# A change to a kernel

A Trainium2 kernel in Tile. Each change is traced through the code before it is run; then its result is given, and at the end why.

## The inputs

From the reference program:

~~~python
D_MODEL = 1024
BATCH = 1
SEQ = 256
DEPTH = 2
SGU_CHUNK = 128
SGU_GROUPS = 4
SGU_WIDTH = 512
SGU_GROUP_W = SGU_WIDTH // SGU_GROUPS
SSM_WIDTH = 512
SSM_GROUP = 16
SSM_GROUPS = SSM_WIDTH // SSM_GROUP
SSM_STATE = 64
DT_MIN = 0.001
DT_MAX = 0.1
ATT_HEADS = 8
HEAD_DIM = 64
ATT_WIDTH = ATT_HEADS * HEAD_DIM
MOBA_BLOCK = 256
MOBA_TOPK = 3
Q_CHUNK = 128
N_BRANCH = 3
IN_COLS = 2 * SGU_WIDTH + SSM_WIDTH + 3 * ATT_WIDTH + N_BRANCH * D_MODEL
D_FF = -(-8 * D_MODEL // (3 * 256)) * 256
DN_ALPHA = (2 * DEPTH) ** 0.25
DN_BETA = (8 * DEPTH) ** -0.25
LN_EPS = 1e-5
NEG_INF = -1e30
kernel_name = "gated_hybrid_gmlp_s5_moba_deepnorm"
~~~

The reference program's inputs, by name, type and shape:

~~~text
x: float32 [1, 256, 1024]
w_in: float32 [2, 1024, 6144]
sgu_ln_g: float32 [2, 512]
sgu_ln_b: float32 [2, 512]
sgu_w: float32 [2, 4, 128, 128]
sgu_b: float32 [2, 4, 128]
ssm_lambda_re: float32 [2, 32, 64]
ssm_lambda_im: float32 [2, 32, 64]
ssm_log_dt: float32 [2, 32]
ssm_b_re: float32 [2, 32, 64, 16]
ssm_b_im: float32 [2, 32, 64, 16]
ssm_c_re: float32 [2, 32, 16, 64]
ssm_c_im: float32 [2, 32, 16, 64]
ssm_d: float32 [2, 512]
glu_w: float32 [2, 512, 512]
glu_b: float32 [2, 512]
w_branch_a: float32 [2, 512, 1024]
w_branch_b: float32 [2, 512, 1024]
w_branch_c: float32 [2, 512, 1024]
w_out: float32 [2, 1024, 1024]
ln1_g: float32 [2, 1024]
ln1_b: float32 [2, 1024]
ffn_w1: float32 [2, 1024, 2816]
ffn_w3: float32 [2, 1024, 2816]
ffn_w2: float32 [2, 2816, 1024]
ln2_g: float32 [2, 1024]
ln2_b: float32 [2, 1024]
~~~

## The kernel

This version passes the check below. Parts that the changes do not touch are left out, as marked.

~~~python
import math
from contextlib import ExitStack
import concourse.bass as bass
import concourse.tile as tile
from concourse import mybir
from concourse._compat import with_exitstack
from concourse.masks import make_identity
F32 = mybir.dt.float32
F32R = mybir.dt.float32r
I32 = mybir.dt.int32
AF = mybir.ActivationFunctionType
OP = mybir.AluOpType
AX = mybir.AxisListType
P = 128
D = 1024
S = 256
DEPTH = 2
KD = D // P
FFT = 22
ALPHA = (2 * DEPTH) ** 0.25
EPS = 1e-5
GC = 0.044715
GS = math.sqrt(2.0 / math.pi)
BIG = 2.56e32
RAW, NSP, LOOK = 4, 6, 4
SSM_AT, SSM_STEP = (12.5, 8.5), (2.35, 2.6)
ATT_AT, ATT_STEP = 16.5, 2.3
W2_STEP = (3, 2, 2, 2, 2, 2, 2, 2, 1)
def on_pool(i):
    l, i = divmod(i, NPC)
    if l == 0 and i < 9:
        return i % 2 == 0 and i >= 2
    return i in ON_POOL
ON_POOL = (0, 1, 2, 3, 72, 73, 74, 75)
def piece_plan():
    plan = []
    plan += [("in_as", 2560, q) for q in range(4)]
    plan += [("in_ws", 1024 + P * m, 0) for m in range(4)]
    plan += [("in_ws", 2048 + P * m, 0) for m in range(4)]
    plan += [("in_ws", 1536 + P * m, 0) for m in range(4)]
    plan += [("in_as", 512, q) for q in range(4)]
    plan += [("in_ws", P * m, 0) for m in range(4)]
    for b in (0, 2):
        for c in range(2):
            plan += [("in_as", 3072 + b * D + 512 * c, q) for q in range(4)]
            plan += [("br" + "abc"[b], 512 * c, q) for q in range(2)]
    plan += [("in_as", 3072 + D + 512 * c, q) for c in range(2) for q in range(4)]
    plan += [("glu", m, 0) for m in range(2)]
    plan += [("brb", 512 * c, q) for c in range(2) for q in range(2)]
    plan += [("out", 512 * c, q) for c in range(2) for q in range(4)]
    plan += [("w1as", 0, q) for q in range(4)] + [("w3as", 0, q) for q in range(4)]
    done = 0
    for i in range(9):
        m = 4 + 2 * i
        plan += [("w1", m, 0), ("w1", m + 1, 0), ("w3", m, 0), ("w3", m + 1, 0)]
        plan += [("w2", kk, 0) for kk in range(done, done + W2_STEP[i])]
        done += W2_STEP[i]
    plan += [("w2", kk, 0) for kk in range(done, FFT)]
    return plan
PLAN = piece_plan()
NPC = len(PLAN)
class Weights:
    def __init__(self, nc, pool, wts):
        self.nc, self.pool, self.wts = nc, pool, wts
        self.n = DEPTH * NPC
        self.raw, self.split = {}, {}
        self.nr = self.ns = self.at = self.fin = 0
    def load(self, upto):
        while self.nr < min(upto, self.n):
            t = self.pool.tile([P, 1024], F32, tag="raw", name=f"raw{self.nr}", bufs=RAW)
            self.nc.sync.dma_start(t, self.wts[self.nr])
            self.raw[self.nr] = t
            self.nr += 1
    def advance(self):
        nc = self.nc
        while self.ns < min(self.at + LOOK, self.fin + NSP, self.n):
            i = self.ns
            self.load(i + 1)
            t = self.raw.pop(i)
            hi = self.pool.tile([P, 1024], F32R, tag="whi", name=f"whi{i}", bufs=NSP)
            lo = self.pool.tile([P, 1024], F32R, tag="wlo", name=f"wlo{i}", bufs=NSP)
            nc.scalar.activation(hi, t, AF.Copy)
            eng = nc.gpsimd if on_pool(i) else nc.vector
            eng.tensor_tensor(lo, t, hi.bitcast(F32), OP.subtract)
            self.split[i] = (hi, lo)
            self.ns += 1
            self.load(i + 1 + RAW)
    def get(self, what):
        assert PLAN[self.at % NPC][0] == what, (PLAN[self.at % NPC], what)
        self.at += 1
        self.advance()
        return self.split.pop(self.at - 1)
    def finish(self):
        self.fin += 1
        self.advance()
class Flow:
    def __init__(self):
        self.pos, self.n, self.events = 0.0, 0, []
    def at(self, t, f):
        self.events.append((t, self.n, f))
        self.n += 1
    def after(self, d, f):
        self.at(self.pos + d, f)
    def tick(self, d=0.5):
        self.pos += d
        while True:
            due = [e for e in self.events if e[0] <= self.pos + 1e-9]
            if not due:
                return
            e = min(due, key=lambda e: e[:2])
            self.events.remove(e)
            e[2]()
@with_exitstack
def tile_hybrid_trunk(ctx: ExitStack, tc: tile.TileContext, x, xt, wts, prm, sbc, sgw, sgb, lng, sgl, out):
    nc = tc.nc
    V, A, G, T_ = nc.vector, nc.scalar, nc.gpsimd, nc.tensor
    cp = ctx.enter_context(tc.tile_pool(name="cp", bufs=1))
    wp = ctx.enter_context(tc.tile_pool(name="wp", bufs=1))
    sp = ctx.enter_context(tc.tile_pool(name="sp", bufs=1))
    psum = ctx.enter_context(tc.tile_pool(name="psum", bufs=1, space=bass.MemoryType.PSUM))
    ctx.enter_context(tc.manual_schedule())
    def work(tag, shape=(P, 512), name=None, bufs=2):
        return sp.tile(list(shape), F32, tag=tag, name=name or tag, bufs=bufs)
    turn = {}
    def bank(group, name):
        n = turn.get(group, 0)
        turn[group] = n + 1
        return psum.tile([P, 512], F32, tag=f"b{group[n % len(group)]}", name=name)
    MAIN, PV, BU, SC, PY, PT, TR = (0, 1, 2), (3,), (4,), (5,), (6,), (7,), (4, 5)
    ACC, FF, TRF = (0, 1, 2, 3), (4, 5, 6, 7), (6, 7)
    W = Weights(nc, wp, wts)
    fl = Flow()
    tick, after = fl.tick, fl.after
    prs = cp.tile([P, 56 * DEPTH], F32, name="prs")
    xT = cp.tile([P, 2, KD, S], F32R, name="xT")
    xres = [cp.tile([P, D], F32, name=f"xres{t}") for t in range(2)]
    ident = cp.tile([P, P], F32, name="ident")
    dist = cp.tile([P, 384], F32, name="dist")
    mhalf = cp.tile([P, 1], F32, name="mhalf")
    cpad = cp.tile([P, 2, 16, 32], F32, name="cpad")
    xtmp = [wp.tile([P, 1024], F32, tag="raw", name=f"xt{i}", bufs=RAW) for i in range(2)]
    nc.sync.dma_start(xtmp[0], xt[0])
    W.load(1)
    nc.sync.dma_start(prs, prm)
    nc.sync.dma_start(xtmp[1], xt[1])
    W.load(2)
    def split_x(src, t, k0, n=4):
        hi = xT[:, 0, k0:k0 + n, t * P:(t + 1) * P]
        A.activation(hi, src, AF.Copy)
        V.tensor_tensor(xT[:, 1, k0:k0 + n, t * P:(t + 1) * P], src, hi.bitcast(F32), OP.subtract)
    def x_first(t):
        for h in range(2):
            split_x(xtmp[t].rearrange("p (k s) -> p k s", k=8)[:, 4 * h:4 * h + 4, :], t, 4 * h)
    x_first(0)
    W.at = -2
    W.advance()
    x_first(1)
    W.at = 0
    for t in range(2):
        nc.sync.dma_start(xres[t], x[t])
    make_identity(nc, ident)
    G.iota(dist[:, 0:128], pattern=[[-1, 128]], base=0, channel_multiplier=1, allow_small_or_imprecise_dtypes=True)
    G.iota(dist[:, 128:384], pattern=[[-1, 256]], base=128, channel_multiplier=1, allow_small_or_imprecise_dtypes=True)
    G.affine_select(dist[:, 0:128], dist[:, 0:128], pattern=[[-1, 128]], compare_op=OP.is_ge, fill=BIG,
                    base=0, channel_multiplier=1)
    G.affine_select(dist[:, 128:384], dist[:, 128:384], pattern=[[-1, 256]], compare_op=OP.is_ge, fill=BIG,
                    base=128, channel_multiplier=1)
    G.memset(mhalf, -0.5)
    G.memset(cpad, 0.0)
    NS = DEPTH * 16
    par = {n: cp.tile([P, NS], F32, name="par_" + n) for n in ("r", "c", "s", "cr", "ci")}
    d_half = cp.tile([P, 4 * DEPTH], F32, name="d_half")
    gb_half = cp.tile([P, 4 * DEPTH], F32, name="gb_half")
    ops = []
    def ssm_params():
        lre, lim, ldt = prs[:, 0:NS], prs[:, NS:2 * NS], prs[:, 2 * NS:3 * NS]
        scr = work("gq", name="scr", bufs=3)
        free = [scr[:, NS * i:NS * i + NS] for i in range(512 // NS)]
        def ts(o, i, s1, op0, s2=None, op1=None):
            if s2 is None:
                ops.append(lambda: V.tensor_scalar(o, i, s1, None, op0))
            else:
                ops.append(lambda: V.tensor_scalar(o, i, s1, s2, op0, op1))
        def tt(*a):
            ops.append(lambda: V.tensor_tensor(*a))
        def stt(*a):
            ops.append(lambda: V.scalar_tensor_tensor(*a))
# ... lines 188 to 190 left out
        def horner(o, z, cs):
            ts(o, z, cs[0], OP.mult)
            for c in cs[1:]:
                stt(o, o, c, z, OP.add, OP.mult)
        def exp_parts(z):
            ts(ta, z, 89.0, OP.min, -104.0, OP.max)
            ts(tb, ta, 1.0 / math.log(2.0), OP.mult, magic, OP.add)
            ts(tb, tb, magic, OP.subtract)
            stt(ta, tb, -0.693359375, ta, OP.mult, OP.add)
            stt(ta, tb, 2.12194440e-4, ta, OP.mult, OP.add)
            horner(em, ta, [1.0 / math.factorial(k) for k in range(8, 0, -1)])
            ts(tb, tb, 128.0, OP.min, -127.0, OP.max)
            ts(ti, tb, 127.0, OP.add, 8388608.0, OP.mult)
            return ti.bitcast(F32)
# ... lines 205 to 244 left out
    def run_ops(n):
        for f in ops[:n]:
            f()
        del ops[:n]
    def mm(o, l, r, start, stop):
        T_.matmul(o, l, r, start=start, stop=stop, skip_group_check=True)
    def mm3(o, wh, wl, ah, al, start, stop, w_moves):
        prods = ((wh, ah), (wh, al), (wl, ah))
        for n, (w, a) in enumerate(prods):
            l, r = (a, w) if w_moves else (w, a)
            mm(o, l, r, start and n == 0, stop and n == 2)
    def act_stationary(what, lhs, ktiles, evac, order="kt", mid=None, group=None, name="pa"):
        npc = ktiles // 2
        outs = [None, None]
        pcs = []
        def go(q, t):
            if q == 0:
                outs[t] = bank(group or MAIN, f"{name}{t}")
            h, l = pcs[q]
            for kk in range(2):
                k = 2 * q + kk
                mm3(outs[t], h[:, 512 * kk:512 * kk + 512], l[:, 512 * kk:512 * kk + 512],
                    lhs(0, k, t), lhs(1, k, t), k == 0, k == ktiles - 1, True)
            if q == npc - 1:
                after(1.0, lambda: evac(t, outs[t]))
        if order == "kt":
            for q in range(npc):
                pcs.append(W.get(what))
                go(q, 0)
                tick()
                go(q, 1)
                W.finish()
                tick()
        else:
            for q in range(npc):
                pcs.append(W.get(what))
                if q == npc - 1 and mid:
                    mid()
                go(q, 0)
                tick()
            for q in range(npc):
                go(q, 1)
                W.finish()
                tick()
    def x_lhs(part, k, t):
        return xT[:, part, k, t * P:(t + 1) * P]
    def w_stationary(what, o):
        h, l = W.get(what)
        for k in range(KD):
            mm3(o, h[:, P * k:P * k + P], l[:, P * k:P * k + P], xT[:, 0, k, :], xT[:, 1, k, :],
                k == 0, k == KD - 1, False)
            if k == 3:
                tick()
        W.finish()
        tick()
    def ws_pair(what, name, group=None):
        b = bank(group or MAIN, name).rearrange("p (m s) -> p m s", m=2)
        for m in range(2):
            w_stationary(what, b[:, m, :])
        return b
    def gelu2(o, src, half=False, then=None, d=0.5):
        shp = list(src.shape)
        q = work("gq", name="gq", bufs=3)[:, :math.prod(shp[1:])]
        if len(shp) == 3:
            q = q.rearrange("p (a b) -> p a b", a=shp[1])
        A.activation(q, src, AF.Square, scale=math.sqrt(GC * (4 if half else 1)))
        def f1():
            V.scalar_tensor_tensor(q, q, 1.0, src, OP.add, OP.mult)
            A.activation(q, q, AF.Tanh, scale=GS * (2 if half else 1))
            after(d, f2)
        def f2():
            V.scalar_tensor_tensor(o, q, 1.0, src, OP.add, OP.mult)
            if then:
                after(d, then)
        after(d, f1)
    def rstd_of(st, eps):
        mv = sp.tile([P, 2], F32, tag="mv", name="mv", bufs=2)
        V.bn_aggr(mv, st)
        ve = sp.tile([P, 1], F32, tag="ve", name="ve", bufs=2)
        G.tensor_scalar(ve, mv[:, 1:2], eps, None, OP.add)
        rs = sp.tile([P, 1], F32, tag="rs", name="rs", bufs=2)
        G.tensor_tensor(rs, ve, mhalf, OP.pow)
        return mv[:, 0:1], rs
    lns = {}
    def ln_half(t, h, ps):
        c = slice(512 * h, 512 * h + 512)
        if h == 0:
            lns[t] = sp.tile([P, 2, 6], F32, tag="bst", name="bst", bufs=2)
        V.scalar_tensor_tensor(xres[t][:, c], xres[t][:, c], ALPHA, ps, OP.mult, OP.add)
        V.bn_stats(lns[t][:, h, :], xres[t][:, c])
    def ln_fin(t, gb, last):
        y = xres[t]
        mu, rs = rstd_of(lns.pop(t), EPS)
        for h in range(2):
            c = slice(512 * h, 512 * h + 512)
            V.scalar_tensor_tensor(y[:, c], y[:, c], mu, gb[0][:, c], OP.subtract, OP.mult)
            V.scalar_tensor_tensor(y[:, c], y[:, c], rs, gb[1][:, c], OP.mult, OP.add)
            if last:
                nc.sync.dma_start(out[t * P:(t + 1) * P, c], y[:, c])
    def tr4(src, group, name):
        b = bank(group, name).rearrange("p (k s) -> p k s", k=4)
        for k in range(4):
            T_.transpose(b[:, k, :], src[:, P * k:P * k + P], ident)
        return b
    def x_transpose(t, h, group):
        b = tr4(xres[t][:, 512 * h:512 * h + 512], group, "xtp")
        split_x(b, t, 4 * h)
    def split(hi, lo, src, scale=None):
        if scale is None:
            A.activation(hi, src, AF.Copy)
            V.tensor_tensor(lo, src, hi.bitcast(F32), OP.subtract)
        else:
            A.activation(hi, src, AF.Copy, scale=scale)
            V.scalar_tensor_tensor(lo, src, scale, hi.bitcast(F32), OP.mult, OP.subtract)
    def bcast(dst, src, n):
        nc.sync.dma_start(dst, bass.AP(tensor=src.tensor, offset=src.offset, ap=[[0, P], [1, n]]))
    def br_tiles(name):
        return [sp.tile([P, 4, S], F32R, tag="br" + s, name=name + s, bufs=2) for s in "hl"]
    def ssm_load(l):
        bst = work("tg", name="bst", bufs=4).rearrange("p (c i h) -> p c i h", c=2, i=16)
        nc.sync.dma_start(bst.rearrange("p c i h -> p (c i h)"), sbc[l, 0])
        cst = work("tg", name="cst", bufs=4).rearrange("p (c i h) -> p c i h", c=2, i=16)
        nc.sync.dma_start(cst.rearrange("p c i h -> p (c i h)"), sbc[l, 1])
        return bst, cst
    def ssm_bbar(l, bst, cst):
        bb = sp.tile([P, 2, 16, 32], F32, tag="qT", name="bb")
        G.memset(bb, 0.0)
        bq = work("gq", (P, 2, 16, 16), name="bq", bufs=3)
        lc = slice(16 * l, 16 * l + 16)
        bc = {n: par[n][:, lc].unsqueeze(2).to_broadcast([P, 16, 16]) for n in ("cr", "ci")}
        for c in range(2):
            G.tensor_tensor(bq[:, 0], bst[:, 0], bc["cr" if c == 0 else "ci"], OP.mult)
            G.tensor_tensor(bq[:, 1], bst[:, 1], bc["ci" if c == 0 else "cr"], OP.mult)
            for q in range(2):
                pr = slice(64 * q, 64 * q + 64)
                G.tensor_tensor(bb[pr, c, :, 16 * q:16 * q + 16], bq[pr, 0], bq[pr, 1],
                                OP.subtract if c == 0 else OP.add)
        for c in range(2):
            for q in range(2):
                G.tensor_scalar(cpad[64 * q:64 * q + 64, c, :, 16 * q:16 * q + 16], cst[64 * q:64 * q + 64, c],
                                0.5 if c == 0 else -0.5, None, OP.mult)
        return bb
    def b_transpose(bb, group):
        bt = [cp.tile([P, 2, 4, P], F32R, tag="bt" + s, name="bt" + s) for s in "hl"]
        for c in range(2):
            b = tr4(bb[:, c].rearrange("p i h -> p (i h)"), group, "btp")
            split(bt[0][:, c], bt[1][:, c], b)
        return bt
    def table_ops(l, tab, tm, E, i0, n):
        todo = []
        jj = slice(i0, i0 + n)
# ... lines 396 to 398 left out
        def step(m, ii, w):
            cm = tab[:, ii, 0:1, m - 1:m].to_broadcast([P, w, 2, m])
            sm = tab[:, ii, 1:2, m - 1:m].to_broadcast([P, w, 2, m])
            nw = tab[:, ii, :, m:2 * m]
            u = tm[:, :w * 2 * m].rearrange("p (i c t) -> p i c t", i=w, c=2)
            E.tensor_tensor(u, tab[:, ii, :, 0:m], sm, OP.mult)
            E.tensor_tensor(nw, tab[:, ii, :, 0:m], cm, OP.mult)
            E.tensor_tensor(nw[:, :, 0], nw[:, :, 0], u[:, :, 1], OP.subtract)
            E.tensor_tensor(nw[:, :, 1], nw[:, :, 1], u[:, :, 0], OP.add)
        m = 1
        while m < P:
            w = min(n, 256 // m)
            for i in range(i0, i0 + n, w):
                todo.append(lambda m=m, i=i, w=w: step(m, slice(i, i + w), w))
            m *= 2
        return todo
    tab = cp.tile([P, 16, 2, P], F32, name="tab")
    prep = {}
    bst0 = ssm_load(0)
    tm0 = [work("gq", name=f"tm{i}", bufs=3) for i in range(2)]
    for i in range(14):
        fl.at(0.5 * i, lambda: run_ops(6))
    def prep0():
        prep["bb"] = ssm_bbar(0, *bst0)
        for f in table_ops(0, tab, tm0[1], G, 8, 8):
            f()
        dv = table_ops(0, tab, tm0[0], V, 0, 8)
        for n in range(0, len(dv), 2):
            after(0.5 + 0.25 * n, lambda n=n: [f() for f in dv[n:n + 2]])
    fl.at(7.0, prep0)
    fl.at(10.0, lambda: prep.update(bt=b_transpose(prep["bb"], TR)))
    late = None
    for l in range(DEPTH):
        turn.clear()
        base = float(l * NPC)
        fl.pos = base
        def at(t, f):
            fl.at(base + t, f)
        sg_g = work("tg", name="sg_g", bufs=4)
        sg_b = work("tg", name="sg_b", bufs=4)
        bcast(sg_g, sgl[l, 0], 512)
        bcast(sg_b, sgl[l, 1], 512)
        wtr = sp.tile([P, 4, P], F32, tag="wtr", name="wtr")
        nc.sync.dma_start(wtr, sgw[l])
        at(2, lambda: G.affine_select(wtr, wtr, pattern=[[0, 4], [1, P]], compare_op=OP.is_ge, fill=0.0,
                                      base=0, channel_multiplier=-1))
        sgbt = sp.tile([P, 4, P], F32, tag="sgbt", name="sgbt")
        bcast(sgbt.rearrange("p g t -> p (g t)"), sgb[l], 512)
        vt = [sp.tile([P, 512], F32, tag=f"vt{t}", name=f"vt{t}") for t in range(2)]
        act_stationary("in_as", x_lhs, KD, lambda t, b: A.activation(vt[t], b, AF.Copy), order="tk", mid=late)
        uT = [sp.tile([P, 4, S], F32R, tag="uT" + s, name="uT" + s) for s in "hl"]
        for m2 in range(2):
            b = ws_pair("in_ws", "pu")
            mc = slice(2 * m2, 2 * m2 + 2)
            after(0.5, lambda b=b, mc=mc: split(uT[0][:, mc, :], uT[1][:, mc, :], b))
        zt = []
        zf = sp.tile([P, 4, S], F32, tag="zf", name="zf")
        ss = {}
        def ssm_bu(i):
            j, r = divmod(i, 4)
            rr = slice(32 * r, 32 * r + 32)
            bt = prep["bt"]
            b = bank(BU, "pbu")
            for c in range(2):
                mm3(b[:, c * S:c * S + S], bt[0][rr, c, j, :], bt[1][rr, c, j, :], uT[0][rr, j, :], uT[1][rr, j, :],
                    True, True, False)
            ss[i] = b.rearrange("p (c h s) -> p c h s", c=2, h=2)
        def cs_of(i):
            return [tab[:, i, c, :].unsqueeze(1).unsqueeze(1).to_broadcast([P, 2, 2, P]) for c in range(2)]
        def ssm_demod(i):
            b, cs = ss[i], cs_of(i)
            a1 = work("sa", (P, 2, 2, P))
            a2 = work("sb", (P, 2, 2, P))
            v = work("sv", (P, 2, 2, P), bufs=1)
            V.tensor_tensor(a1, b, cs[0], OP.mult)
            V.tensor_tensor(a2, b, cs[1], OP.mult)
            G.tensor_tensor(v[:, 0], a1[:, 0], a2[:, 1], OP.add)
            G.tensor_tensor(v[:, 1], a1[:, 1], a2[:, 0], OP.subtract)
            ss[i] = v
        def ssm_scan(i):
            v = ss[i]
            g = work("sg", (P, 2, 2, P), bufs=1)
            rb = par["r"][:, 16 * l + i:16 * l + i + 1].to_broadcast([P, P])
            for c in range(2):
                V.tensor_tensor_scan(g[:, c, 0], rb, v[:, c, 0], 0.0, OP.mult, OP.add)
            ini = sp.tile([P, 2, 2], F32, tag="ini", name="ini", bufs=2)
            e = g[:, :, 0, P - 1]
            V.tensor_scalar(ini[:, 0], e, tab[:, i, 1, P - 1:P], None, OP.mult)
            V.scalar_tensor_tensor(ini[:, 1, 0:1], e[:, 0:1], tab[:, i, 0, P - 1:P], ini[:, 0, 1:2], OP.mult, OP.subtract)
            V.scalar_tensor_tensor(ini[:, 1, 1:2], e[:, 1:2], tab[:, i, 0, P - 1:P], ini[:, 0, 0:1], OP.mult, OP.add)
            for c in range(2):
                V.tensor_tensor_scan(g[:, c, 1], rb, v[:, c, 1], ini[:, 1, c:c + 1], OP.mult, OP.add)
            ss[i] = g
        def ssm_mod(i):
            g, cs = ss[i], cs_of(i)
            a1 = work("sa", (P, 2, 2, P))
            a2 = work("sb", (P, 2, 2, P))
            h = work("sh", (P, 2, 2, P))
            V.tensor_tensor(a1, g, cs[0], OP.mult)
            V.tensor_tensor(a2, g, cs[1], OP.mult)
            G.tensor_tensor(h[:, 0], a1[:, 0], a2[:, 1], OP.subtract)
            G.tensor_tensor(h[:, 1], a1[:, 1], a2[:, 0], OP.add)
            ss[i] = h
        ys = {}
        def ssm_y(i):
            j, r = divmod(i, 4)
            h = ss.pop(i)
            if r == 0:
                ys[j] = bank(PY, "py")
            o = ys[j][32 * r:32 * r + 32, 0:S]
            for c in range(2):
                T_.matmul(o, cpad[:, c, i, :], h[:, c].rearrange("p h s -> p (h s)"), start=c == 0, stop=c == 1,
                          skip_group_check=True, tile_position=(0, 32 * r))
            if r == 3:
                after(0.5, lambda: ssm_z(j))
        def ssm_z(j):
            xh = work("gx", (P, S), bufs=1)
            dd = d_half[:, 4 * l + j:4 * l + j + 1]
            V.scalar_tensor_tensor(xh, uT[0][:, j, :].bitcast(F32), dd, ys[j][:, 0:S], OP.mult, OP.add)
            V.scalar_tensor_tensor(xh, uT[1][:, j, :].bitcast(F32), dd, xh, OP.mult, OP.add)
            gelu2(zf[:, j, :], xh, half=True, then=lambda: fl.at(max(fl.pos, base + 37 + j), lambda: z_split(j)))
        def z_split(j):
            if not zt:
                zt.extend(br_tiles("z"))
            split(zt[0][:, j, :], zt[1][:, j, :], zf[:, j, :])
        for i in range(16):
            t0 = SSM_AT[l] + SSM_STEP[l] * i
            at(t0, lambda i=i: ssm_bu(i))
            at(t0 + 1, lambda i=i: ssm_demod(i))
            at(t0 + 2, lambda i=i: ssm_scan(i))
            at(t0 + 2.5, lambda i=i: ssm_mod(i))
            at(t0 + 4, lambda i=i: ssm_y(i))
        kT = sp.tile([P, 4, S], F32, tag="kT", name="kT")
        qT = None
        for n, sc in enumerate((1.0, 0.125)):
            if n == 1:
                qT = sp.tile([P, 4, S], F32, tag="qT", name="qT")
            for m2 in range(2):
                b = ws_pair("in_ws", "pkq")
                dst = (kT, qT)[n][:, 2 * m2:2 * m2 + 2, :]
# ... lines 539 to 541 left out
        def att_s(h):
            m, o = divmod(h, 2)
            rr = slice(64 * o, 64 * o + 64)
            b = bank(SC, "pss")
            T_.matmul(b[:, 0:128], qT[rr, m, 0:P], kT[rr, m, 0:P], start=True, stop=True, skip_group_check=True)
            T_.matmul(b[:, 128:384], qT[rr, m, P:S], kT[rr, m, :], start=True, stop=True, skip_group_check=True)
            at_s[h] = b
        def att_max(h):
            sc = work("as", (P, 384))
            V.scalar_tensor_tensor(sc, dist, -(2.0 ** -(h + 1)), at_s[h][:, 0:384], OP.mult, OP.add)
            st = sp.tile([P, 3, 2], F32, tag="ast", name="ast", bufs=3)
            seg = [sc[:, 0:128], sc[:, 128:384]]
            for i in range(2):
                V.tensor_reduce(st[:, 0, i:i + 1], seg[i], AX.X, OP.max, negate=True)
            for i in range(2):
                A.activation(seg[i], seg[i], AF.Exp, bias=st[:, 0, i:i + 1], accum_out=st[:, 1, i:i + 1])
            at_s[h] = sc, st, seg
        def att_norm(h):
            sc, st, seg = at_s[h]
            V.reciprocal(st[:, 2], st[:, 1])
            for i in range(2):
                G.tensor_scalar(seg[i], seg[i], st[:, 2, i:i + 1], None, OP.mult)
        def att_t(h):
            sc = at_s.pop(h)[0]
            b = bank(PT, "ppt")
            for i in range(3):
                T_.transpose(b[:, P * i:P * i + P], sc[:, P * i:P * i + P], ident)
            pt = work("at", (P, 384), bufs=1)
            A.activation(pt, b[:, 0:384], AF.Copy)
            at_s[h] = pt
        def att_v(h):
            m, o = divmod(h, 2)
            pt = at_s.pop(h)
            if o == 0:
                at_o[m] = bank(PV, "ppv")
            po = at_o[m][64 * o:64 * o + 64]
            hc = slice(64 * h, 64 * h + 64)
            tp = (0, 64 * o)
            T_.matmul(po[:, 0:256], vt[0][:, hc], pt[:, 0:256], start=True, stop=False, skip_group_check=True,
                      tile_position=tp)
            T_.matmul(po[:, 128:256], vt[1][:, hc], pt[:, 256:384], start=False, stop=True, skip_group_check=True,
                      tile_position=tp)
            if o == 1:
                if not brc:
                    brc.extend(br_tiles("brc"))
                after(0.5, lambda: split(brc[0][:, m, :], brc[1][:, m, :], at_o[m][:, 0:S]))
        for h in range(8):
# ... lines 589 to 592 left out
            at(t0 + 3, lambda h=h: att_t(h))
            at(t0 + 4, lambda h=h: att_v(h))
        vv = sp.tile([P, 2, 512], F32, tag="mrg", name="vv", bufs=2)
        def sg_ln(t):
            y = vv[:, t, :]
            st = sp.tile([P, 2, 6], F32, tag="bst", name="bst", bufs=2)
            V.bn_stats(st[:, 0, :], y)
            mu, rs = rstd_of(st[:, 0:1, :], 4 * EPS)
            V.scalar_tensor_tensor(y, y, mu, sg_g, OP.subtract, OP.mult)
            after(0.5, lambda: V.scalar_tensor_tensor(y, y, rs, sg_b, OP.mult, OP.add))
        act_stationary("in_as", x_lhs, KD, lambda t, b: gelu2(vv[:, t, :], b, then=lambda: sg_ln(t)))
        uu = sp.tile([P, 4, S], F32, tag="mrg", name="uu", bufs=2)
        for m2 in range(2):
            b = ws_pair("in_ws", "psu")
            after(0.5, lambda b=b, m2=m2: gelu2(uu[:, 2 * m2:2 * m2 + 2, :], b))
        bra = br_tiles("bra")
        def sgu_mix(t, d):
            b = bank(PT, "pmx").rearrange("p (g t) -> p g t", g=4)
            for g in range(4):
                T_.matmul(b[:, g, :], vv[:, t, P * g:P * g + P], wtr[:, g, :], start=True, stop=True,
                          skip_group_check=True)
            def f():
                tm = work("gq", (P, 4, P), name="sgm", bufs=3)
                V.tensor_tensor(tm, b, sgbt, OP.add)
                tcs = slice(t * P, t * P + P)
                V.scalar_tensor_tensor(tm, uu[:, :, tcs], 0.5, tm, OP.mult, OP.mult)
                split(bra[0][:, :, tcs], bra[1][:, :, tcs], tm)
            after(d, f)
        at(24.5, lambda: sgu_mix(0, 1.5))
        at(26.5, lambda: sgu_mix(1, 0.5))
        merged = []
        def gates(c):
            tg = [None, None]
            def evac(t, b):
                tg[t] = work("tg", name=f"tg{t}", bufs=4)
                A.activation(tg[t], b, AF.Tanh, scale=0.5)
            act_stationary("in_as", x_lhs, KD, evac, name="pg")
            return tg
        def merge(t, c, tg, ps, first):
            cc = slice(512 * c, 512 * c + 512)
            if first:
                V.scalar_tensor_tensor(merged[t][:, cc], tg, 1.0, ps, OP.add, OP.mult)
            else:
                V.scalar_tensor_tensor(tg, tg, 1.0, ps, OP.add, OP.mult)
                G.tensor_tensor(merged[t][:, cc], merged[t][:, cc], tg, OP.add)
        def br_lhs(br):
            return lambda part, k, t: br[part][:, k, t * P:(t + 1) * P]
        for n, (b, br) in enumerate((("a", bra), ("c", brc))):
            for c in range(2):
                tg = gates(c)
                if n == c == 0:
                    merged = [sp.tile([P, D], F32, tag="mrg", name=f"mg{t}", bufs=2) for t in range(2)]
                act_stationary("br" + b, br_lhs(br), 4,
                               lambda t, ps, c=c, tg=tg, n=n: merge(t, c, tg[t], ps, n == 0), name="pb")
        tgb = [gates(c) for c in range(2)]
        brb = br_tiles("brb")
        def glu_evac(b, m2):
            t = work("gq", (P, 2, S), name="gl", bufs=3)
            for m in range(2):
                mi = 2 * m2 + m
                A.activation(t[:, m], b[:, m], AF.Tanh, scale=0.5, bias=gb_half[:, 4 * l + mi:4 * l + mi + 1])
            mc = slice(2 * m2, 2 * m2 + 2)
            V.scalar_tensor_tensor(t, t, 1.0, zf[:, mc, :], OP.add, OP.mult)
            split(brb[0][:, mc, :], brb[1][:, mc, :], t, 0.5)
        for m2 in range(2):
            h_, l_ = W.get("glu")
            b = bank(MAIN, "pglu").rearrange("p (m s) -> p m s", m=2)
            for m in range(2):
                for k in range(4):
                    c0 = (4 * m + k) * P
                    mm3(b[:, m, :], h_[:, c0:c0 + P], l_[:, c0:c0 + P], zt[0][:, k, :], zt[1][:, k, :],
                        k == 0, k == 3, False)
                if m == 1:
                    W.finish()
                    after(0.5, lambda b=b, m2=m2: glu_evac(b, m2))
                tick()
        def m_transpose(t, h):
            b = tr4(merged[t][:, 512 * h:512 * h + 512], TR, "mtp")
            ks, tcs = slice(4 * h, 4 * h + 4), slice(t * P, t * P + P)
            split(xT[:, 0, ks, tcs], xT[:, 1, ks, tcs], b, 0.5)
        pcs = []
        def branch_b(t, c):
            o = bank(MAIN, f"pbb{t}{c}")
            for q in range(2):
                if t == 0:
# ... lines 678 to 695 left out
        gb1 = []
        def load_gb(gb, n):
            for i in range(2):
                gb.append(sp.tile([P, D], F32, tag="mrg", name=f"ln{n}{i}", bufs=2))
                bcast(gb[i], lng[l, n, i], D)
        def out_mid():
            m_transpose(1, 0)
            m_transpose(1, 1)
            load_gb(gb1, 0)
        act_stationary("out", x_lhs, KD, lambda t, b: ln_half(t, 0, b), order="tk", mid=out_mid, name="po")
        def out_evac(t, b):
            ln_half(t, 1, b)
            ln_fin(t, gb1, False)
        act_stationary("out", x_lhs, KD, out_evac, order="tk", name="po")
        for h in range(2):
            x_transpose(0, h, TRF)
        tick(0.5)
        fl.pos -= 0.5
        turn.clear()
        gb2 = []
        def swi(o, p1, p3, then):
            t = work("sa", name="swt")
            if len(p1.shape) == 3:
                t = t.rearrange("p (a b) -> p a b", a=p1.shape[1])
            A.activation(t, p1, AF.Tanh, scale=0.5)
            def f():
                V.scalar_tensor_tensor(t, t, 1.0, p1, OP.add, OP.mult)
                V.tensor_tensor(o, t, p3, OP.mult)
                after(0.5, then)
            after(0.5, f)
        hT = {}
        h0 = br_tiles("h0")
        for i in range(4):
            hT[i] = (h0, i)
        p1 = {}
        act_stationary("w1as", x_lhs, KD, p1.__setitem__, order="tk", group=FF, name="p1",
                       mid=lambda: [x_transpose(1, h, TRF) for h in range(2)])
        def h_first(t, p3):
            hh = work("sb", name="hh")
            def tr():
                b = tr4(hh, TRF, "htp")
                tcs = slice(t * P, t * P + P)
                after(0.5, lambda: split(h0[0][:, :, tcs], h0[1][:, :, tcs], b, 0.5))
            swi(hh, p1[t], p3, lambda: after(0.5, tr))
        act_stationary("w3as", x_lhs, KD, h_first, order="tk", group=FF, name="p3")
        after(1.0, lambda: load_gb(gb2, 1))
        if l + 1 < DEPTH:
            def prep1():
                bs = ssm_load(l + 1)
                def f():
                    prep["bb"] = ssm_bbar(l + 1, *bs)
                    for f_ in table_ops(l + 1, tab, work("gq", name="tm", bufs=3), G, 0, 16):
                        f_()
                after(2.0, f)
            after(6.0, prep1)
            after(30.0, lambda: prep.update(bt=b_transpose(prep["bb"], TRF)))
        a2 = {}
        def w2_part(kk, t, c, pc):
            if kk == 0:
                a2[t, c] = bank(ACC, f"f{t}{c}")
            tiles, i = hT[kk]
            cs = slice(512 * c, 512 * c + 512)
            mm3(a2[t, c], pc[0][:, cs], pc[1][:, cs], tiles[0][:, i, t * P:(t + 1) * P],
                tiles[1][:, i, t * P:(t + 1) * P], kk == 0, kk == FFT - 1, True)
        done = 0
        for i in range(9):
            pp = [ws_pair(w, "p" + w, FF) for w in ("w1", "w3")]
            if i % 2 == 0:
                hc = br_tiles("hc")
            hh = work("sb", (P, 2, S), name="hh2")
            s = slice(2 * (i % 2), 2 * (i % 2) + 2)
            after(0.5, lambda hh=hh, pp=pp, hc=hc, s=s: swi(
                hh, pp[0], pp[1], lambda: split(hc[0][:, s, :], hc[1][:, s, :], hh, 0.5)))
            for k in range(2):
                hT[4 + 2 * i + k] = (hc, 2 * (i % 2) + k)
            for _ in range(W2_STEP[i]):
                pc = W.get("w2")
                for t in range(2):
                    for c in range(2):
# ... lines 775 to 779 left out
        last = []
        for t in range(2):
            for c in range(2):
                for n, kk in enumerate(range(done, FFT)):
                    if t == c == 0:
                        last.append(W.get("w2"))
                    w2_part(kk, t, c, last[n])
                    if t == c == 1:
                        W.finish()
                    tick(0.25)
                after(0.25, lambda t=t, c=c: ln_half(t, c, a2[t, c]))
            after(0.25, lambda t=t: ln_fin(t, gb2, l == DEPTH - 1))
        if l < DEPTH - 1:
            x_transpose(0, 0, TRF)
            x_transpose(0, 1, TRF)
            late = lambda: [x_transpose(1, h, TR) for h in range(2)]
        tick(1.0)
        fl.pos = base + NPC
    assert not fl.events
_ARGS = ["x", "xt", "wts", "prm", "sbc", "sgw", "sgb", "lng", "sgl"]
def layout(inp):
# ... lines 801 to 809 left out
    def act_st(w, c, q):
        return w[256 * q:256 * q + 256, c:c + 512].reshape(2, P, 512).transpose(1, 0, 2).reshape(P, 1024)
    def w_st(w, c):
        return w[:, c:c + P].reshape(-1, P, P).transpose(1, 0, 2).reshape(P, -1)
# ... lines 814 to 834 left out
    def states(z):
        return z.reshape(DEPTH, 16, P).transpose(2, 0, 1).reshape(P, DEPTH * 16)
    def chans(z):
        return z.reshape(DEPTH, 4, P).transpose(2, 0, 1).reshape(P, DEPTH * 4)
# ... lines 839 to 851 left out
def kernel(**inputs):
# ... lines 853 to 859 left out
    for name in _ARGS:
        v = data[name]
        arrays[f"in_{name}_dram"] = v
        args.append(nc.dram_tensor(f"in_{name}_dram", v.shape, _mybir.dt.from_np(v.dtype), kind="ExternalInput").ap())
    args.append(nc.dram_tensor("out_0_dram", (S, D), _mybir.dt.float32, kind="ExternalOutput").ap())
# ... lines 865 to 869 left out
~~~

## The check

Each version is built for the chip and then run in the instruction-level simulator with its race detector on. The run must end, and the outputs must be finite and agree with the reference within bounds. A version can fail by a data race, a semaphore race, a deadlock, NaN or inf, wrong values, a read of memory that it has not written, or a refusal by the build. The simulator fills memory that was never written with NaN and refuses most reads of bytes that still belong to an earlier tile. Tile gives a tile its slot at its first write; tiles of one tag take their slots in the order in which the code first writes them, while other ready work may be reordered; a deadlock over slots is found when the kernel is built.

## Change 1, to the kernel above

~~~diff
--- before.py
+++ after.py
@@ -22,8 +22,8 @@
 GC = 0.044715
 GS = math.sqrt(2.0 / math.pi)
 BIG = 2.56e32
-RAW, NSP, LOOK = 4, 6, 4
-SSM_AT, SSM_STEP = (12.5, 8.5), (2.35, 2.6)
+RAW, NSP, LOOK = 6, 6, 4
+SSM_AT, SSM_STEP = (12.5, 8.5), (2.25, 2.55)
 ATT_AT, ATT_STEP = 16.5, 2.3
 W2_STEP = (3, 2, 2, 2, 2, 2, 2, 2, 1)
 def on_pool(i):
@@ -44,8 +44,9 @@
         for c in range(2):
             plan += [("in_as", 3072 + b * D + 512 * c, q) for q in range(4)]
             plan += [("br" + "abc"[b], 512 * c, q) for q in range(2)]
-    plan += [("in_as", 3072 + D + 512 * c, q) for c in range(2) for q in range(4)]
+    plan += [("in_as", 3072 + D, q) for q in range(4)] + [("in_as", 3072 + D + 512, q) for q in range(2)]
     plan += [("glu", m, 0) for m in range(2)]
+    plan += [("in_as", 3072 + D + 512, q) for q in range(2, 4)]
     plan += [("brb", 512 * c, q) for c in range(2) for q in range(2)]
     plan += [("out", 512 * c, q) for c in range(2) for q in range(4)]
     plan += [("w1as", 0, q) for q in range(4)] + [("w3as", 0, q) for q in range(4)]
@@ -127,13 +128,13 @@
         turn[group] = n + 1
         return psum.tile([P, 512], F32, tag=f"b{group[n % len(group)]}", name=name)
     MAIN, PV, BU, SC, PY, PT, TR = (0, 1, 2), (3,), (4,), (5,), (6,), (7,), (4, 5)
-    ACC, FF, TRF = (0, 1, 2, 3), (4, 5, 6, 7), (6, 7)
+    ACC, FF, TRF, GL = (0, 1, 2, 3), (4, 5, 6, 7), (6, 7), (5, 7)
     W = Weights(nc, wp, wts)
     fl = Flow()
     tick, after = fl.tick, fl.after
     prs = cp.tile([P, 56 * DEPTH], F32, name="prs")
     xT = cp.tile([P, 2, KD, S], F32R, name="xT")
-    xres = [cp.tile([P, D], F32, name=f"xres{t}") for t in range(2)]
+    xres = [None, None]
     ident = cp.tile([P, P], F32, name="ident")
     dist = cp.tile([P, 384], F32, name="dist")
     mhalf = cp.tile([P, 1], F32, name="mhalf")
@@ -156,8 +157,6 @@
     W.advance()
     x_first(1)
     W.at = 0
-    for t in range(2):
-        nc.sync.dma_start(xres[t], x[t])
     make_identity(nc, ident)
     G.iota(dist[:, 0:128], pattern=[[-1, 128]], base=0, channel_multiplier=1, allow_small_or_imprecise_dtypes=True)
     G.iota(dist[:, 128:384], pattern=[[-1, 256]], base=128, channel_multiplier=1, allow_small_or_imprecise_dtypes=True)
@@ -275,6 +274,8 @@
                 go(q, 1)
                 W.finish()
                 tick()
+                if q == npc // 2 - 1 and mid:
+                    mid()
         else:
             for q in range(npc):
                 pcs.append(W.get(what))
@@ -332,15 +333,15 @@
             lns[t] = sp.tile([P, 2, 6], F32, tag="bst", name="bst", bufs=2)
         V.scalar_tensor_tensor(xres[t][:, c], xres[t][:, c], ALPHA, ps, OP.mult, OP.add)
         V.bn_stats(lns[t][:, h, :], xres[t][:, c])
-    def ln_fin(t, gb, last):
+    def ln_fin(t, gb, store=None):
         y = xres[t]
         mu, rs = rstd_of(lns.pop(t), EPS)
         for h in range(2):
             c = slice(512 * h, 512 * h + 512)
             V.scalar_tensor_tensor(y[:, c], y[:, c], mu, gb[0][:, c], OP.subtract, OP.mult)
             V.scalar_tensor_tensor(y[:, c], y[:, c], rs, gb[1][:, c], OP.mult, OP.add)
-            if last:
-                nc.sync.dma_start(out[t * P:(t + 1) * P, c], y[:, c])
+            if store is not None:
+                nc.sync.dma_start(store[t][:, c], y[:, c])
     def tr4(src, group, name):
         b = bank(group, name).rearrange("p (k s) -> p k s", k=4)
         for k in range(4):
@@ -367,7 +368,7 @@
         nc.sync.dma_start(cst.rearrange("p c i h -> p (c i h)"), sbc[l, 1])
         return bst, cst
     def ssm_bbar(l, bst, cst):
-        bb = sp.tile([P, 2, 16, 32], F32, tag="qT", name="bb")
+        bb = sp.tile([P, 2, 16, 32], F32, tag="zf", name="bb")
         G.memset(bb, 0.0)
         bq = work("gq", (P, 2, 16, 16), name="bq", bufs=3)
         lc = slice(16 * l, 16 * l + 16)
@@ -412,6 +413,9 @@
                 todo.append(lambda m=m, i=i, w=w: step(m, slice(i, i + w), w))
             m *= 2
         return todo
+    dram = ctx.enter_context(tc.tile_pool(name="dram", bufs=1, space=bass.MemoryType.DRAM))
+    keep = [dram.tile([P, D], F32, name=f"keep{t}") for t in range(2)]
+    outs = [out[t * P:(t + 1) * P] for t in range(2)]
     tab = cp.tile([P, 16, 2, P], F32, name="tab")
     prep = {}
     bst0 = ssm_load(0)
@@ -442,7 +446,7 @@
         nc.sync.dma_start(wtr, sgw[l])
         at(2, lambda: G.affine_select(wtr, wtr, pattern=[[0, 4], [1, P]], compare_op=OP.is_ge, fill=0.0,
                                       base=0, channel_multiplier=-1))
-        sgbt = sp.tile([P, 4, P], F32, tag="sgbt", name="sgbt")
+        sgbt = work("tg", (P, 4, P), name="sgbt", bufs=4)
         bcast(sgbt.rearrange("p g t -> p (g t)"), sgb[l], 512)
         vt = [sp.tile([P, 512], F32, tag=f"vt{t}", name=f"vt{t}") for t in range(2)]
         act_stationary("in_as", x_lhs, KD, lambda t, b: A.activation(vt[t], b, AF.Copy), order="tk", mid=late)
@@ -452,7 +456,7 @@
             mc = slice(2 * m2, 2 * m2 + 2)
             after(0.5, lambda b=b, mc=mc: split(uT[0][:, mc, :], uT[1][:, mc, :], b))
         zt = []
-        zf = sp.tile([P, 4, S], F32, tag="zf", name="zf")
+        zf = []
         ss = {}
         def ssm_bu(i):
             j, r = divmod(i, 4)
@@ -467,9 +471,9 @@
             return [tab[:, i, c, :].unsqueeze(1).unsqueeze(1).to_broadcast([P, 2, 2, P]) for c in range(2)]
         def ssm_demod(i):
             b, cs = ss[i], cs_of(i)
-            a1 = work("sa", (P, 2, 2, P))
-            a2 = work("sb", (P, 2, 2, P))
-            v = work("sv", (P, 2, 2, P), bufs=1)
+            a1 = work("sa", (P, 2, 2, P), bufs=1)
+            a2 = work("sb", (P, 2, 2, P), bufs=1)
+            v = work("sv", (P, 2, 2, P), bufs=2)
             V.tensor_tensor(a1, b, cs[0], OP.mult)
             V.tensor_tensor(a2, b, cs[1], OP.mult)
             G.tensor_tensor(v[:, 0], a1[:, 0], a2[:, 1], OP.add)
@@ -491,8 +495,8 @@
             ss[i] = g
         def ssm_mod(i):
             g, cs = ss[i], cs_of(i)
-            a1 = work("sa", (P, 2, 2, P))
-            a2 = work("sb", (P, 2, 2, P))
+            a1 = work("sa", (P, 2, 2, P), bufs=1)
+            a2 = work("sb", (P, 2, 2, P), bufs=1)
             h = work("sh", (P, 2, 2, P))
             V.tensor_tensor(a1, g, cs[0], OP.mult)
             V.tensor_tensor(a2, g, cs[1], OP.mult)
@@ -516,18 +520,20 @@
             dd = d_half[:, 4 * l + j:4 * l + j + 1]
             V.scalar_tensor_tensor(xh, uT[0][:, j, :].bitcast(F32), dd, ys[j][:, 0:S], OP.mult, OP.add)
             V.scalar_tensor_tensor(xh, uT[1][:, j, :].bitcast(F32), dd, xh, OP.mult, OP.add)
-            gelu2(zf[:, j, :], xh, half=True, then=lambda: fl.at(max(fl.pos, base + 37 + j), lambda: z_split(j)))
+            if not zf:
+                zf.append(sp.tile([P, 4, S], F32, tag="zf", name="zf"))
+            gelu2(zf[0][:, j, :], xh, half=True, then=lambda: fl.at(max(fl.pos, base + 37 + j), lambda: z_split(j)))
         def z_split(j):
             if not zt:
                 zt.extend(br_tiles("z"))
-            split(zt[0][:, j, :], zt[1][:, j, :], zf[:, j, :])
+            split(zt[0][:, j, :], zt[1][:, j, :], zf[0][:, j, :])
         for i in range(16):
             t0 = SSM_AT[l] + SSM_STEP[l] * i
             at(t0, lambda i=i: ssm_bu(i))
             at(t0 + 1, lambda i=i: ssm_demod(i))
             at(t0 + 2, lambda i=i: ssm_scan(i))
             at(t0 + 2.5, lambda i=i: ssm_mod(i))
-            at(t0 + 4, lambda i=i: ssm_y(i))
+            at(t0 + 4.5, lambda i=i: ssm_y(i))
         kT = sp.tile([P, 4, S], F32, tag="kT", name="kT")
         qT = None
         for n, sc in enumerate((1.0, 0.125)):
@@ -560,13 +566,13 @@
             sc, st, seg = at_s[h]
             V.reciprocal(st[:, 2], st[:, 1])
             for i in range(2):
-                G.tensor_scalar(seg[i], seg[i], st[:, 2, i:i + 1], None, OP.mult)
+                A.activation(seg[i], seg[i], AF.Copy, scale=st[:, 2, i:i + 1])
         def att_t(h):
             sc = at_s.pop(h)[0]
             b = bank(PT, "ppt")
             for i in range(3):
                 T_.transpose(b[:, P * i:P * i + P], sc[:, P * i:P * i + P], ident)
-            pt = work("at", (P, 384), bufs=1)
+            pt = work("at", (P, 384))
             A.activation(pt, b[:, 0:384], AF.Copy)
             at_s[h] = pt
         def att_v(h):
@@ -620,13 +626,18 @@
             after(d, f)
         at(24.5, lambda: sgu_mix(0, 1.5))
         at(26.5, lambda: sgu_mix(1, 0.5))
+        def load_x():
+            for t in range(2):
+                xres[t] = sp.tile([P, D], F32, tag=("kT", "qT")[t], name=f"xres{t}")
+                nc.sync.dma_start(xres[t], x[t] if l == 0 else keep[t])
+        at(ATT_AT + ATT_STEP * 7 + 8, load_x)
         merged = []
-        def gates(c):
+        def gates(c, mid=None):
             tg = [None, None]
             def evac(t, b):
                 tg[t] = work("tg", name=f"tg{t}", bufs=4)
                 A.activation(tg[t], b, AF.Tanh, scale=0.5)
-            act_stationary("in_as", x_lhs, KD, evac, name="pg")
+            act_stationary("in_as", x_lhs, KD, evac, mid=mid, name="pg")
             return tg
         def merge(t, c, tg, ps, first):
             cc = slice(512 * c, 512 * c + 512)
@@ -644,7 +655,7 @@
                     merged = [sp.tile([P, D], F32, tag="mrg", name=f"mg{t}", bufs=2) for t in range(2)]
                 act_stationary("br" + b, br_lhs(br), 4,
                                lambda t, ps, c=c, tg=tg, n=n: merge(t, c, tg[t], ps, n == 0), name="pb")
-        tgb = [gates(c) for c in range(2)]
+        tgb = [gates(0)]
         brb = br_tiles("brb")
         def glu_evac(b, m2):
             t = work("gq", (P, 2, S), name="gl", bufs=3)
@@ -652,20 +663,22 @@
                 mi = 2 * m2 + m
                 A.activation(t[:, m], b[:, m], AF.Tanh, scale=0.5, bias=gb_half[:, 4 * l + mi:4 * l + mi + 1])
             mc = slice(2 * m2, 2 * m2 + 2)
-            V.scalar_tensor_tensor(t, t, 1.0, zf[:, mc, :], OP.add, OP.mult)
+            V.scalar_tensor_tensor(t, t, 1.0, zf[0][:, mc, :], OP.add, OP.mult)
             split(brb[0][:, mc, :], brb[1][:, mc, :], t, 0.5)
-        for m2 in range(2):
-            h_, l_ = W.get("glu")
-            b = bank(MAIN, "pglu").rearrange("p (m s) -> p m s", m=2)
-            for m in range(2):
-                for k in range(4):
-                    c0 = (4 * m + k) * P
-                    mm3(b[:, m, :], h_[:, c0:c0 + P], l_[:, c0:c0 + P], zt[0][:, k, :], zt[1][:, k, :],
-                        k == 0, k == 3, False)
-                if m == 1:
-                    W.finish()
-                    after(0.5, lambda b=b, m2=m2: glu_evac(b, m2))
-                tick()
+        def glu():
+            for m2 in range(2):
+                h_, l_ = W.get("glu")
+                b = bank(GL, "pglu").rearrange("p (m s) -> p m s", m=2)
+                for m in range(2):
+                    for k in range(4):
+                        c0 = (4 * m + k) * P
+                        mm3(b[:, m, :], h_[:, c0:c0 + P], l_[:, c0:c0 + P], zt[0][:, k, :], zt[1][:, k, :],
+                            k == 0, k == 3, False)
+                    if m == 1:
+                        W.finish()
+                        after(0.5, lambda b=b, m2=m2: glu_evac(b, m2))
+                    tick()
+        tgb.append(gates(1, glu))
         def m_transpose(t, h):
             b = tr4(merged[t][:, 512 * h:512 * h + 512], TR, "mtp")
             ks, tcs = slice(4 * h, 4 * h + 4), slice(t * P, t * P + P)
@@ -705,7 +718,7 @@
         act_stationary("out", x_lhs, KD, lambda t, b: ln_half(t, 0, b), order="tk", mid=out_mid, name="po")
         def out_evac(t, b):
             ln_half(t, 1, b)
-            ln_fin(t, gb1, False)
+            ln_fin(t, gb1)
         act_stationary("out", x_lhs, KD, out_evac, order="tk", name="po")
         for h in range(2):
             x_transpose(0, h, TRF)
@@ -714,7 +727,7 @@
         turn.clear()
         gb2 = []
         def swi(o, p1, p3, then):
-            t = work("sa", name="swt")
+            t = work("sa", name="swt", bufs=1)
             if len(p1.shape) == 3:
                 t = t.rearrange("p (a b) -> p a b", a=p1.shape[1])
             A.activation(t, p1, AF.Tanh, scale=0.5)
@@ -731,12 +744,12 @@
         act_stationary("w1as", x_lhs, KD, p1.__setitem__, order="tk", group=FF, name="p1",
                        mid=lambda: [x_transpose(1, h, TRF) for h in range(2)])
         def h_first(t, p3):
-            hh = work("sb", name="hh")
+            hh = work(("sb", "sg")[t], name="hh", bufs=1)
             def tr():
                 b = tr4(hh, TRF, "htp")
                 tcs = slice(t * P, t * P + P)
                 after(0.5, lambda: split(h0[0][:, :, tcs], h0[1][:, :, tcs], b, 0.5))
-            swi(hh, p1[t], p3, lambda: after(0.5, tr))
+            swi(hh, p1[t], p3, lambda: after(1.0, tr))
         act_stationary("w3as", x_lhs, KD, h_first, order="tk", group=FF, name="p3")
         after(1.0, lambda: load_gb(gb2, 1))
         if l + 1 < DEPTH:
@@ -762,7 +775,7 @@
             pp = [ws_pair(w, "p" + w, FF) for w in ("w1", "w3")]
             if i % 2 == 0:
                 hc = br_tiles("hc")
-            hh = work("sb", (P, 2, S), name="hh2")
+            hh = work("sb", (P, 2, S), name="hh2", bufs=1)
             s = slice(2 * (i % 2), 2 * (i % 2) + 2)
             after(0.5, lambda hh=hh, pp=pp, hc=hc, s=s: swi(
                 hh, pp[0], pp[1], lambda: split(hc[0][:, s, :], hc[1][:, s, :], hh, 0.5)))
@@ -788,7 +801,7 @@
                         W.finish()
                     tick(0.25)
                 after(0.25, lambda t=t, c=c: ln_half(t, c, a2[t, c]))
-            after(0.25, lambda t=t: ln_fin(t, gb2, l == DEPTH - 1))
+            after(0.25, lambda t=t: ln_fin(t, gb2, keep if l < DEPTH - 1 else outs))
         if l < DEPTH - 1:
             x_transpose(0, 0, TRF)
             x_transpose(0, 1, TRF)
~~~

### Trace

1. The hunks, in order.
   - `RAW` 4→6 (tag `raw`); SSM steps 2.25 and 2.55.
   - `piece_plan`: the two `glu` pieces move between halves of the second b-gate.
   - `GL = (5, 7)`; `xres` starts as `[None, None]` and its early DMA goes.
   - `act_stationary` "kt" calls `mid` after q = npc//2-1.
   - `ln_fin` takes `store`; `bb` moves from tag `qT` to `zf`; DRAM tiles `keep`, list `outs`.
   - `sgbt` moves from its own tag to `tg`, bufs=4; `zf` is created late.
   - `sa`, `sb` bufs=1, `sv` bufs=2; `ssm_y` at +4.5; attention scaling moves from GpSimd to ScalarE; `at` gets 2 buffers.
   - `load_x` puts `xres` in tags `kT`, `qT`; `gates(c, mid)`, `glu()`.
   - `swt`, `hh`, `hh2` use single slots, `hh` for t=1 in `sg`; `tr` comes 0.5 later; the layer's result is stored to `keep` or `outs`.

2. Space. Per partition: raw +8 KiB, xres in `cp` -8, sgbt -2, sa -2, sb -2, sv +2, at +1.5. The net is -2.5 KiB, so SBUF shrinks.

3. Raw slots. First writes are xt0, raw0, xt1, raw1. With `W.at = -2`, `advance` runs i=0 and i=1. At i=0 `self.load(i + 1 + RAW)` is load(7), so raw2..raw6 are issued; raw7, issued at i=1, needs xt1's slot, before `x_first(1)` is emitted. Does that lock? `x_first(1)` needs only xt1's DMA, already issued, and pieces 0 and 1 need raw0 and raw1, also issued. It closes. At i=1 load(8) issues raw7. The prelude therefore ends with raw0..raw7 issued; raw8 is not.

4. Plan against `get`. gates(0) takes four `in_as`; gates(1) takes q=0,1, then `mid` takes two `glu`, then q=2,3. The plan lists 4+2, 2, 2. The asserts hold.

5. glu inputs. It starts at 48+4+2 = 54. In layer 1, ssm_y(15) is at 8.5+38.25+4.5 = 51.25, fired at tick 51.5; ssm_z at 52, gelu steps at 52.5 and 53, z_split at 53.5. zt is written first. The banks b5 and b7 have no attention use left by then (att_t(7) is near 35.6).

6. `xres`. load_x fires at 16.5+16.1+8 = 40.6. kT and qT are last read by att_s(7), near 32.6. The first use is `ln_half` in `out`, after position 60, and `late` of layer 1 runs in the first pieces, while `xres` still names layer 0's tiles. kT of layer 1 is written near 8. `keep[t]` is written by `ln_fin` of layer 0 and read in layer 1, ordered as a tile dependency. This closes.

7. `sa`/`sb` with one slot. demod(i) writes a1 and a2, GpSimd reads them into v, and mod(i) writes them again 1.5 later. GpSimd's read waits on nothing later on VectorE. For FFN, with X the start of w3as: hh(0) is written at X+3 and read by `tr` at X+4.5; hh2 is first written at X+9. htp uses b6 at X+4.5 after p3[0] was read at X+3, and b7 at X+6.5 after p3[1] at X+5. No cycle.

8. `bb` in `zf`. Layer 0: bb written at 7, transposed at 10, zf written after the first ssm_z. Layer 1: bb written in layer 0's FFN after glu_evac read zf. Closed. `A.activation(..., AF.Copy, scale=st[:, 2, i:i+1])` takes a per-partition scale, which the Trainium skill's ScalarE page allows.

9. Tag `tg`, layer 0: is there a free slot for `sgbt`? First writes in order: bst, cst (`ssm_load(0)` before the loop), sg_g, sg_b. That is all four slots. sgbt is the fifth, and `bcast(sgbt...)` is a DMA on `nc.sync` at the head of the layer. sg_g and sg_b are read in `sg_ln`, far later. bst and cst are read in `ssm_bbar`, called by `prep0` at `fl.at(7.0, prep0)`. So the sgbt DMA waits for GpSimd work emitted at 7.0. The old code gave sgbt its own slot and had no such wait.

10. Does that GpSimd work depend on what queues behind sgbt on sync? raw8 is issued at i=2 through load(9), in the first `W.get` of the layer, after sgbt in the sync queue. When is piece 8 split? The limit is min(at+4, fin+6). The "tk" call gets four pieces (pos 0 to 2, limit 6), then four finishes bring ns to 8 by pos 4. The next `get`, at=5, gives min(9, 10) = 9, so piece 8 is split at pos 4.0. `on_pool(8)` in layer 0: 8 < 9, even, ≥ 2, so true: `eng = nc.gpsimd` computes lo(8) from raw8.

11. The chain. GpSimd has lo(8) at pos 4, then `ssm_bbar` at pos 7. lo(8) needs raw8's DMA. raw8 stands behind sgbt on sync. sgbt needs bst's slot, freed by bbar, behind lo(8). The Trainium skill's PSUM page calls the GpSimd queue strict FIFO. VectorE has the same ring: the parameter ops of `run_ops`, up to 6.5, stand behind splits of later odd pieces such as 9. `tc.manual_schedule()` and the placement of work by flow time suggest code order on the queues; with it the ring has no way out.

12. Layer 1: bst and cst are loaded and consumed by `prep1` in layer 0's FFN, so sgbt finds a slot. Only layer 0 locks.

13. Weighing. The other places close; the left-out lines of `branch_b` and `ssm_params` do not bear on the ring. The one finding is the slot ring over `tg`, which is met on every run in code order and should be seen at the build. It would be avoided only if the scheduler moved raw8 ahead of sgbt or bbar ahead of lo(8). The forecast is a deadlock.

Verdict before the run: it deadlocks (chance of passing: 17 in 100).

### Result

The version deadlocked.

~~~text
DeadlockException: Deadlock detected!
Tile sgbt_151 (needed by I-152, InstDMACopy from kernel.py::361) is waiting for a slot of tag 'tg' of pool 'sp' (bufs=4); all of that tag's slots are held by bst_139, cst_141, sg_b_146, sg_g_145.
If the tiles on a line above must be live at the same time, raise bufs= for their tag or give some of them another tag.
  line 878, in kernel: with _tile.TileContext(nc) as tc:
~~~

## Trying a fix

Steps 9 to 11 found it: the message's sgbt_151 is the fifth `tg` tile, while bst_139, cst_141, sg_g_145 and sg_b_146 hold all four slots. Issuing that `bcast` after `prep0` keeps the shared tag; position 12 precedes the first use, after 24.5.

~~~diff
--- before.py
+++ after.py
@@ -448,5 +448,5 @@
                                       base=0, channel_multiplier=-1))
         sgbt = work("tg", (P, 4, P), name="sgbt", bufs=4)
-        bcast(sgbt.rearrange("p g t -> p (g t)"), sgb[l], 512)
+        at(12, lambda: bcast(sgbt.rearrange("p g t -> p (g t)"), sgb[l], 512))
         vt = [sp.tile([P, 512], F32, tag=f"vt{t}", name=f"vt{t}") for t in range(2)]
         act_stationary("in_as", x_lhs, KD, lambda t, b: A.activation(vt[t], b, AF.Copy), order="tk", mid=late)
~~~

At position 12 `ssm_bbar` has already been emitted, so bst and cst can release slots without needing a DMA behind sgbt. The mix reads sgbt at 26 and 27; gate tiles enter `tg` only near 28.5, after `sg_ln` and both mixes. Layer 1 meets the same order. SBUF is unchanged. The remaining risk is a fault hidden behind this build error, among the new single slots, the DRAM tiles or the scaled copy. Chance of passing: 80 in 100.

The patched version passed the check.

The run confirms that the shared four-slot `tg` can stay once sgbt's load is issued at 12; the patched version was not run on a chip. The patch cures the fault for the check. It gives up only the early start of that load, and the 2 KiB saved on sgbt is kept. The pass covers the other hunks together and proves none of them alone. The first gate tile of the layer enters `tg` at 28, not near 28.5, which is the second one's time; both still come after `sg_ln` and both mixes.

## Why change 1 failed

Deciding rule, from the message and the code: where `tc.manual_schedule()` keeps the queues in code order, a fifth live tile of a four-slot tag needs a release that does not depend on work queued behind it. Before the change, `tag="sgbt"` gave the tile a slot of its own, so in layer 0 its load waited for no reader.

That the wait closes through raw8 and lo(8) stays likely, as the message does not print those links.

On a chip. The build stops while the instructions are being ordered, so no program exists and nothing reaches a chip.

The trace in hindsight. The trace's forecast of a deadlock was right. Steps 9 to 11 decided it. The message confirms the tag, the waiting tile and the holders; the pass of the patched version, which moves only this load, agrees with the ring but does not print its links.

Steps 5 and 6 took attention times from a `t0` whose lines are left out. Step 11 took `tc.manual_schedule()` to mean code order, a guess that the result fits. Step 12's view that layer 1 finds a slot at the head of the layer was not run: the patched version passes with the load at 12 in both layers. Step 6 put the write of layer 1's kT near 8, which is false: the first two k pieces run from 8 to 10, so the write comes no earlier than 10. Its conclusion still holds, as `late` has run by then.

To carry over. When a tile's own tag is merged into a shared one, list that tag's first writes in code order. For each one past its bufs, check that the readers freeing the needed slot do not depend on work queued behind that write.
